# A change to a kernel

A Trainium2 kernel in raw Bass. Each change is traced through the code before it is run; then its result is given, and at the end why.

## The inputs

From the reference program:

~~~python
D_MODEL = 1024
BATCH = 1
SEQ = 512
DEPTH = 2
HEAD_DIM = 64
ROT_DIM = HEAD_DIM // 4
ROPE_THETA = 500000.0
A_HEADS = (D_MODEL // 2) // (2 * HEAD_DIM)
B_HEADS = (D_MODEL // 2) // HEAD_DIM
KV_LORA = D_MODEL // 4
IDX_HEADS = 4
IDX_DIM = 64
TOPK_MAX = 256
QBLOCK = 128
C_WIDTH = D_MODEL // 2
CONV_W = 3
POOL_WINDOWS = (2, 4, 8, 16)
POOL_WIDTH = D_MODEL // 2
POOL_GROUP = POOL_WIDTH // len(POOL_WINDOWS)
MEM_LEN = 256
X_HEADS = 4
X_HEAD_DIM = D_MODEL // 8
D_FF = 4 * D_MODEL
EPS = 1e-6
N_EVEN = (DEPTH + 1) // 2
N_ODD = DEPTH // 2
EVEN_SPLITS = (A_HEADS * 2 * HEAD_DIM, A_HEADS * 2 * HEAD_DIM, A_HEADS * 2 * HEAD_DIM,
               B_HEADS * HEAD_DIM, KV_LORA, IDX_HEADS * IDX_DIM, IDX_DIM, IDX_HEADS)
EVEN_IN = sum(EVEN_SPLITS)
ODD_SPLITS = (C_WIDTH, C_WIDTH, C_WIDTH, POOL_WIDTH)
ODD_IN = sum(ODD_SPLITS)
DEPTH_2 = 1
CHUNK = 64
D_MIX = D_MODEL
GROUP_W = D_MIX // 4
SB_HEADS = 4
SB_HEAD_DIM = GROUP_W // SB_HEADS
SB_BLOCK = 128
RG_BLOCKS = 4
def setup_inputs(seed=0):
    out = dict(first_inputs(seed))
    for name, value in second_inputs(seed + 1).items():
        if name != "x":
            out[name + "_2"] = value
    return out
def setup_inputs(seed=0):
    import zlib
    import numpy as np
    out = dict(_drawn_inputs(seed))
    spreads = {}
    factors = {'g_xattn': 4.033,
     'gq_x': 4.012,
     'gk_x': 3.884,
     'gq_b': 3.889,
     'gk_b': 3.334,
     'norm_ffn_g_2': 2.744}
    for name, (base, spread) in spreads.items():
        noise = np.random.default_rng([zlib.crc32(name.encode()), seed]).standard_normal(out[name].shape)
        drawn = base * np.exp(spread * noise) if base else spread * noise
        out[name] = __import__('jax').numpy.asarray(drawn.astype(out[name].dtype))
    for name, factor in factors.items():
        out[name] = (out[name] * factor).astype(out[name].dtype)
    return out
~~~

## The kernel

This version passes the check below. Parts that the changes do not touch are left out, as marked.

~~~python
from contextlib import ExitStack
import concourse.bass as bass
from concourse import mybir
ALU = mybir.AluOpType
ACT = mybir.ActivationFunctionType
AX = mybir.AxisListType.X
F32 = mybir.dt.float32
I32 = mybir.dt.int32
U32 = mybir.dt.uint32
F32R = mybir.dt.float32r
BF16 = mybir.dt.bfloat16
P = 128
D = 1024
S = 512
KT = D // P
TT = S // P
# ... lines 17 to 27 left out
        self.sem = k.ctx.enter_context(k.nc.semaphore(name))
        self.base = 0
    def at(self, n):
        return self.base + n
# ... lines 32 to 35 left out
        self.sem = k.ctx.enter_context(k.nc.semaphore(name))
        self.count = 0
    def step(self, eng, ins):
        self.count += 1
        ins.then_inc(self.sem, 1)
        eng.wait_ge(self.sem, self.count)
# ... lines 42 to 65 left out
class Core:
    def __init__(self, nc, ctx, ins, out):
        self.nc, self.ctx, self.ins, self.out = nc, ctx, ins, out
# ... lines 69 to 72 left out
        self.ident = self.sb("ident", [P, P])
# ... lines 74 to 76 left out
        self.eps = self.sb("eps", [P, 1])
        self.psum = ctx.enter_context(nc.psum_tensor("psum", [P, 8, 512], F32))
# ... lines 79 to 84 left out
        self.input_rounded = Signal(self, "input_rounded")
        self.input_split = Signal(self, "input_split")
        self.bank_full = Signal(self, "bank_full")
        self.bank_free = Signal(self, "bank_free")
        self.small_loaded = Signal(self, "small_loaded")
# ... lines 90 to 93 left out
        self.turned = Signal(self, "turned")
        self.turned_even = Signal(self, "turned_even")
        self.turned_odd = Signal(self, "turned_odd")
        self.squares = Signal(self, "squares")
        self.roots = Signal(self, "roots")
# ... lines 99 to 110 left out
        self.pool_made = Signal(self, "pool_made")
# ... lines 112 to 121 left out
    def sb(self, name, shape, dtype=F32, ctx=None):
        self.tensors += 1
        return (ctx or self.ctx).enter_context(self.nc.sbuf_tensor(f"{name}_{self.tensors}", shape, dtype))
    def col(self, name, i, n=1):
        r, at = self.place[name]
        return self.cols[:, r, at + i:at + i + n]
# ... lines 128 to 160 left out
        at = 0
# ... lines 162 to 180 left out
    for at in (512, 1536, 1024):
# ... lines 182 to 190 left out
    for at, width in SECOND_UNITS:
# ... lines 192 to 327 left out
def norm_and_turn(k, x, tiles, gain, dst, y=None):
# ... lines 329 to 379 left out
def attention_products(k, pe, units, probs, attnT, comps):
    n = len(units)
    def scores(u):
# ... lines 383 to 385 left out
        for c in range(comps):
            last = un["mask"] is None
            ins = pe.matmul(score_bank(k, units, u, c), un["q"][c], un["k"][c], start=True, stop=last)
            if not last:
                ident, mask, col0 = un["mask"]
# ... lines 391 to 436 left out
def attention(k, units, scale, neg_lambda=None, probs=None):
    n = len(units)
    comps = 2 if neg_lambda is not None else 1
    with ExitStack() as ctx:
# ... lines 441 to 447 left out
        with k.block() as block:
# ... lines 449 to 487 left out
            def _(act):
                for u in range(n):
# ... lines 490 to 492 left out
                    for c in range(comps):
                        act.activation(probs[:, u % 2, c, 0:units[u]["keys"]], score_bank(k, units, u, c), ACT.Exp,
                                       bias=neg[:, u % 2, c:c + 1], scale=scale,
# ... lines 496 to 501 left out
def dense_bank(k, pe, products, width, n, ring, split=False):
# ... lines 503 to 513 left out
class TileNorm:
    TURNED = 6
    def __init__(self, k, ctx, gain, dst, first=()):
# ... lines 517 to 552 left out
    def save_even(self, dve, t):
        k = self.k
        dve.wait_ge(k.turned.sem, k.turned.at(2 * t + 1))
        _, dst, gain = self.tiles[t]
# ... lines 557 to 559 left out
    def save_odd(self, act, t):
        k = self.k
        act.wait_ge(k.turned.sem, k.turned.at(2 * t + 2))
        _, dst, gain = self.tiles[t]
# ... lines 564 to 572 left out
def out_and_norm(k, mixT, ktiles, gain, dst, memT=None):
# ... lines 574 to 788 left out
def heads_norm(k, groups):
    with ExitStack() as ctx:
# ... lines 791 to 797 left out
        def squares(g):
# ... lines 799 to 854 left out
    ins, nc = k.ins, k.nc
# ... lines 856 to 863 left out
        at = 0
# ... lines 865 to 877 left out
    ins, nc = k.ins, k.nc
# ... lines 879 to 1005 left out
class CrossAttention:
# ... lines 1007 to 1016 left out
        def at(name, shape, dtype, offset):
            return k.nc.alloc_sbuf_tensor_at(f"cross{i}_{name}", shape, dtype, offset=start + offset)
# ... lines 1019 to 1039 left out
        at = 2 + 2 * (h % 2)
# ... lines 1041 to 1043 left out
    def project(self, pe, n, products, split_from=None):
        k = self.k
        bank = k.psum[:, n, :]
        for i, (lhsT, rhs) in enumerate(products):
            if split_from is not None:
                pe.wait_ge(k.input_split.sem, k.input_split.at(split_from + i + 1))
# ... lines 1050 to 1061 left out
    def sum_squares(self, pe):
        k = self.k
        pe.wait_ge(k.turned_even.sem, k.turned_even.at(self.MT))
        pe.wait_ge(k.squares.sem, k.squares.at(self.MT + 4))
# ... lines 1066 to 1101 left out
    def products(self, pe, u):
        k, MT = self.k, self.MT
        pe.wait_ge(k.unit_split.sem, u + 1)
        for t, (products, _) in enumerate(token_banks(k, u, self.memory, tiles=MT)):
            self.project(pe, t, products, 0 if t == 0 else None)
        pe.wait_ge(k.unit_split.sem, u + 2)
        for h, (products, _) in enumerate(feature_banks(k, u + 1, self.tokens)):
            self.project(pe, MT + h, products, KT if h == 0 else None)
            if h == 2:
                self.turn_keys(pe)
        pe.wait_ge(k.unit_split.sem, u + 3)
        of_values = [products for products, _ in token_banks(k, u + 2, self.memory, tiles=MT)]
        self.project(pe, MT + 4, of_values[0])
        self.sum_squares(pe)
        self.scores(pe, 0)
        self.scores(pe, 1)
        self.project(pe, MT + 5, of_values[1])
        for h in range(4):
            self.turn_probs(pe, h)
            if h + 2 < 4:
                self.scores(pe, h + 2)
            self.values(pe, h)
    def save_query(self, act, h):
# ... lines 1125 to 1127 left out
        act.activation(self.sq[:, h, :], k.psum[:, self.MT + h, :], ACT.Square).then_inc(k.squares.sem, 1)
    def exponents(self, act, h):
# ... lines 1130 to 1133 left out
        for t in range(TT):
            n = h * TT + t
            ins = act.activation(self.probs[:, h % 2, t, :], self.score_banks(h)[:, t, :], ACT.Exp,
                                 bias=self.neg[:, h % 2, t:t + 1], scale=self.factor_q[:, n:n + 1],
                                 accum_out=self.sums[:, h % 2, t:t + 1])
        ins.then_inc(k.probs_ready.sem, 1)
    def save_turned_first(self, act, h):
# ... lines 1141 to 1144 left out
        act.activation(self.probsT[:, h % 2, 0, :], k.psum[:, 0, :], ACT.Copy).then_inc(k.turned_odd.sem, 1)
# ... lines 1146 to 1149 left out
    def on_scalar(self, act, u):
        k, MT = self.k, self.MT
        for c in range(KT):
            act.activation(self.memory.high[:, c], self.memory.whole[:, c], ACT.Copy, scale=self.gain[:, c:c + 1])\
               .then_inc(k.input_rounded.sem, 1)
        k.round_unit(act, u + 1)
        for c in range(KT):
            self.tokens[:, c].round(act).then_inc(k.input_rounded.sem, 1)
        for t in range(MT):
            act.wait_ge(k.dve_made.sem, k.dve_made.at(t + 1))
            act.activation(self.sq[:, t, :], self.kk[:, t, :], ACT.Square).then_inc(k.squares.sem, 1)
        act.wait_ge(k.dve_made.sem, k.dve_made.at(MT + 1))
        act.activation(self.rms_k[:, :, :], self.ss_k[:, :, :], ACT.Sqrt, bias=k.eps[:, 0:1], scale=1.0 / P)\
           .then_inc(k.roots.sem, 1)
# ... lines 1164 to 1168 left out
        act.activation(self.rms_q[:, :], k.psum[:, self.SUMS, 0:4 * TT], ACT.Sqrt, bias=k.eps[:, 0:1], scale=1.0 / P)\
           .then_inc(k.roots.sem, 1)
# ... lines 1171 to 1209 left out
    def on_vector(self, dve, u):
        k, MT = self.k, self.MT
        for c in range(KT):
            dve.wait_ge(k.input_rounded.sem, k.input_rounded.at(c + 1))
            dve.scalar_tensor_tensor(out=self.memory.low[:, c], in0=self.memory.whole[:, c], scalar=self.gain[:, c:c + 1],
                                     in1=self.memory.high[:, c].bitcast(F32), op0=ALU.mult, op1=ALU.subtract)\
               .then_inc(k.input_split.sem, 1)
        k.rest_of_unit(dve, u + 1)
        for c in range(KT):
            dve.wait_ge(k.input_rounded.sem, k.input_rounded.at(KT + c + 1))
            self.tokens[:, c].rest(dve).then_inc(k.input_split.sem, 1)
# ... lines 1221 to 1223 left out
        for t in range(MT):
            dve.wait_ge(k.squares.sem, k.squares.at(t + 1))
            ins = dve.reduce_sum(self.ss_k[:, t, :], self.sq[:, t, :].rearrange("p (h w) -> p h w", w=P), AX)
        ins.then_inc(k.dve_made.sem, 1)
        dve.wait_ge(k.roots.sem, k.roots.at(1))
# ... lines 1229 to 1234 left out
        for t in range(MT):
            dve.wait_ge(k.turned.sem, k.turned.at(t + 1))
            dve.tensor_scalar(self.kT[:, :, t * P:(t + 1) * P], k.psum[:, t, :].rearrange("p (h w) -> p h w", w=P),
                              self.gk, None, ALU.mult).then_inc(k.turned_even.sem, 1)
        self.save_values(dve, 0)
        dve.wait_ge(k.roots.sem, k.roots.at(2))
# ... lines 1241 to 1266 left out
        ins = k.unit(u)[:, c].rest(dve)
# ... lines 1268 to 1338 left out
def even_projections(k, ctx, proj, kvb, unselected, lam):
# ... lines 1340 to 1368 left out
    def squares(t):
# ... lines 1370 to 1372 left out
    with k.block() as block:
# ... lines 1374 to 1424 left out
        def _(act):
            def evacuate(n, dst):
                act.wait_ge(k.bank_full.sem, k.bank_full.at(n + 1))
                act.activation(dst, bank(n, dst.shape[-1]), ACT.Copy).then_inc(k.bank_free.sem, 1)
# ... lines 1429 to 1435 left out
            def root_heads(g):
                act.wait_ge(E.summed, g + 1)
                act.activation(ss[:, g], ss[:, g], ACT.Sqrt, bias=k.eps[:, 0:1], scale=1.0 / 64).then_inc(E.rooted, 1)
# ... lines 1439 to 1444 left out
            for c in range(KT):
                act.activation(tokens.high[:, c], k.psum[:, c, :], ACT.Copy, scale=g_mix[:, c:c + 1])\
                   .then_inc(k.input_rounded.sem, 1)
# ... lines 1448 to 1511 left out
        def _(dve):
# ... lines 1513 to 1540 left out
            def invert_heads(g):
                dve.wait_ge(E.rooted, g + 1)
                dve.reciprocal(ss[:, g], ss[:, g]).then_inc(E.inverse, 1)
            k.rest_of_unit(dve, index_u)
            for c in range(KT):
                dve.wait_ge(k.input_rounded.sem, k.input_rounded.at(c + 1))
                dve.scalar_tensor_tensor(out=tokens.low[:, c], in0=k.psum[:, c, :], scalar=g_mix[:, c:c + 1],
                                         in1=tokens.high[:, c].bitcast(F32), op0=ALU.mult, op1=ALU.subtract)\
                   .then_inc(k.input_split.sem, 1)
# ... lines 1550 to 1631 left out
def even_mixer(k, held):
    with ExitStack() as ctx:
# ... lines 1634 to 1654 left out
        with k.block() as block:
            @block.sync
            def _(sp):
                sp.dma_start(k.x[:, :, :], k.ins["x"][0].rearrange("(t p) d -> p t d", p=P))\
                  .then_inc(k.small_loaded.sem, 16)
# ... lines 1660 to 1663 left out
    with k.block() as block:
        @block.vector
        def _(dve):
            dve.wait_ge(k.small_loaded.sem, k.small_loaded.at(16))
# ... lines 1668 to 1679 left out
def even_attention(k, a_tensors, b_tensors, unselected):
    AHEAD, TURNED, OUT = 3, 6, 7
# ... lines 1682 to 1687 left out
    with ExitStack() as ctx:
# ... lines 1689 to 1693 left out
        scored, negmax, probs_ready, inverse, scaled, mixed, turned, copied, out_ready, out_saved = (
            ctx.enter_context(k.nc.semaphore(f"pair_{what}"))
            for what in ("scored", "negmax", "probs_ready", "inverse", "scaled", "mixed", "turned", "copied",
                         "out_ready", "out_saved"))
# ... lines 1698 to 1711 left out
        with k.block() as block:
# ... lines 1713 to 1759 left out
            def _(act):
                def exponents(u):
# ... lines 1762 to 1764 left out
                    for c in range(2):
                        act.activation(probs[:, u % AHEAD, c, 0:units[u].keys], score_banks(u)[:, c, :], ACT.Exp,
                                       bias=neg[:, u % AHEAD, c:c + 1], accum_out=sums[:, u % AHEAD, c:c + 1])\
# ... lines 1768 to 1787 left out
            def _(dve):
# ... lines 1789 to 1791 left out
                def invert(u):
                    dve.wait_ge(probs_ready, 2 * u + 2)
                    dve.reciprocal(inv[:, u % 8, :], sums[:, u % AHEAD, :]).then_inc(inverse, 1)
# ... lines 1795 to 1826 left out
def odd_mixer(k, held):
    PAD, BANKS, POOLED = 16, 6, 6
    u = k.consumed
    with ExitStack() as ctx:
# ... lines 1831 to 1837 left out
        mixT = k.hT
# ... lines 1839 to 1842 left out
        with k.block() as block:
            @block.gpsimd
            def _(pool):
# ... lines 1846 to 1852 left out
                ins.then_inc(k.pool_made.sem, 1)
            @block.sync
            def _(sp):
                sp.dma_start(wp[:, :, :], k.ins["w_pool"][0].rearrange("g c d -> c g d"))\
                  .then_inc(k.small_loaded.sem, 16)
# ... lines 1858 to 1860 left out
            def _(pe):
                for j in range(4):
                    pe.wait_ge(k.unit_split.sem, u + j + 1)
                    for b, (products, width) in enumerate(feature_banks(k, u + j, tokens)):
                        dense_bank(k, pe, products, width, 4 * j + b, BANKS, j == 0 and b == 0)
                        if j == 1:
                            if b == 0:
                                pe.wait_ge(k.small_loaded.sem, k.small_loaded.at(16))
# ... lines 1869 to 1874 left out
            def _(act):
                for c in range(KT):
                    tokens[:, c].round(act).then_inc(k.input_rounded.sem, 1)
                k.round_unit(act, u + 1)
                k.round_unit(act, u + 2)
                for g in range(4):
                    act.wait_ge(product_ready, g + 1)
                    act.activation(mixT[:, 4 + g, :], k.psum[:, POOLED + g % 2, :], ACT.Copy,
                                   scale=k.col("pool_scale", g)).then_inc(product_saved, 1)
# ... lines 1884 to 1886 left out
            def _(dve):
                def pool_windows(g):
                    src = zd[:, g, :]
                    for r in range(g + 1):
                        dst = sums[:, r % 2, :]
# ... lines 1892 to 1909 left out
                for c in range(KT):
                    dve.wait_ge(k.input_rounded.sem, k.input_rounded.at(c + 1))
                    tokens[:, c].rest(dve).then_inc(k.input_split.sem, 1)
                dve.wait_ge(k.pool_made.sem, k.pool_made.at(1))
                for j in range(4):
                    k.rest_of_unit(dve, u + j + 1)
                    for b in range(4):
# ... lines 1917 to 1930 left out
                        else:
                            dve.tensor_tensor(mixT[:, b, :], bank, conv[:, b, :], ALU.mult).then_inc(k.bank_free.sem, 1)
# ... lines 1933 to 1947 left out
def stick_breaking(k, qT, kT, v, o, late, gain, dst):
# ... lines 1949 to 1951 left out
    with ExitStack() as ctx:
# ... lines 1953 to 1955 left out
        ident = k.sb("stick_ident", [P, P], BF16, ctx=ctx)
# ... lines 1957 to 1969 left out
        turned = k.attn_turned
# ... lines 1971 to 1977 left out
        before = [2 * sum(un.keys for un in units[:u]) for u in range(n)]
# ... lines 1979 to 1987 left out
        with k.block() as block:
# ... lines 1989 to 2031 left out
            def _(act):
# ... lines 2033 to 2040 left out
                for u in range(n):
                    act.wait_ge(powers.sem, powers.at(u + 1))
                    act.activation(s[u], s[u], ACT.Ln, bias=1.0).then_inc(logs.sem, 1)
# ... lines 2044 to 2067 left out
                act.activation(rms[:, :], ss[:, :], ACT.Sqrt, bias=k.eps[:, 0:1], scale=1.0 / 256)\
                   .then_inc(k.roots.sem, 1)
                act.wait_ge(k.turned.sem, k.turned.at(2))
                act.activation(dst[:, 1, :], k.psum[:, 1, :], ACT.Copy, scale=gain[:, 1:2]).then_inc(k.turned_odd.sem, 1)
# ... lines 2072 to 2077 left out
            def _(dve):
                k.dve.step(dve, dve.memset(zeros[:, :], 0.0))
                dve.tensor_copy(strict[:, :], k.strict[:, :])
                dve.tensor_copy(ident[:, :], k.ident[:, :]).then_inc(masks.sem, 1)
# ... lines 2082 to 2101 left out
                dve.wait_ge(k.roots.sem, k.roots.at(1))
# ... lines 2103 to 2106 left out
                dve.tensor_scalar(dst[:, 0, :], k.psum[:, 0, :], gain[:, 0:1], None, ALU.mult)\
                   .then_inc(k.turned_even.sem, 1)
# ... lines 2109 to 2131 left out
        ins = dve.scalar_tensor_tensor(out=out[:, back:], in0=bank[:, 0:S - back],
                                       scalar=k.col(weight, tiles * (3 - back) + c), in1=out[:, back:], op0=ALU.mult,
                                       op1=ALU.add)
# ... lines 2135 to 2147 left out
def feature_norm(k, o, group, width, gain, dst, sq, rms, factor=None):
    per_tile = 1 if width == 2 * P else 2 * P // width
    n = TT * per_tile
    roots = rms[:, 0, 0:n]
    spread = sq if per_tile > 1 else sq[:, 0:1, :]
    with k.block() as block:
# ... lines 2154 to 2177 left out
        def _(pe):
            pe.wait_ge(k.dve_made.sem, k.dve_made.at(1))
            for t in range(TT):
                for c in range(2):
                    squares = sq[:, c, t * P:(t + 1) * P]
# ... lines 2183 to 2204 left out
def second_projection(k, I):
    RING_BANKS, SIDE = 6, 6
    u = k.consumed
    with ExitStack() as ctx:
# ... lines 2209 to 2211 left out
        xc, a, mult, th = (k.hT[:, 2 * i:2 * i + 2, :] for i in range(4))
# ... lines 2213 to 2219 left out
        gate, rec, xbc, dt = I.rg_g, I.rg_x, I.xbc, I.dt
# ... lines 2221 to 2227 left out
        before = [sum(len(x) for x in banks[:j]) for j in range(len(banks) + 1)]
# ... lines 2229 to 2235 left out
        def bank_of(j, b):
            n = before[j] + b
            products, width = banks[j][b]
# ... lines 2239 to 2241 left out
        with k.block() as block:
            @block.gpsimd
            def _(pool):
                pool.memset(wbd, 0.0).then_inc(k.pool_made.sem, 1)
            @block.sync
            def _(sp):
                k.load_unit(sp, u + 2)
                sp.dma_start(I.small[:, 0:1], k.ins["m2_dt_bias_2"][0].unsqueeze(1)).then_inc(k.small_loaded.sem, 16)
                sp.wait_ge(k.pool_made.sem, k.pool_made.at(1))
                for i, name in enumerate(("rg_wa_2", "rg_wx_2")):
                    for c in range(2):
                        for n in range(2):
                            at = slice(64 * n, 64 * n + 64)
                            sp.dma_start(wbd[at, i, c, at], k.ins[name][0, 2 * c + n]).then_inc(k.small_loaded.sem, 16)
# ... lines 2256 to 2258 left out
            def _(pe):
                def gates(i):
                    if i == 0:
                        pe.wait_ge(k.bank_free.sem, saved(0, 1))
                        pe.wait_ge(k.small_loaded.sem, k.small_loaded.at(16 * 9))
# ... lines 2264 to 2269 left out
                for j in range(len(banks)):
                    pe.wait_ge(k.unit_split.sem, u + j + 1)
                    for b, (products, width) in enumerate(banks[j]):
# ... lines 2273 to 2276 left out
                        for i, (lhsT, rhs) in enumerate(products):
                            if i >= split:
                                split = i + 1
                                pe.wait_ge(k.input_split.sem, k.input_split.at(split))
# ... lines 2281 to 2288 left out
            def _(act):
                for c in range(KT):
                    tokens[:, c].round(act).then_inc(k.input_rounded.sem, 1)
# ... lines 2292 to 2309 left out
                def silu(c):
                    j, b = (1, c) if c < 4 else (2, c - 4)
                    act.wait_ge(k.bank_free.sem, saved(j, b))
                    act.activation(sig[c], xbc[:, c, :], ACT.Sigmoid).then_inc(silu_made.sem, 1)
# ... lines 2314 to 2327 left out
                act.activation(mult, mult, ACT.Sqrt, scale=-1.0).then_inc(factor_root.sem, 1)
# ... lines 2329 to 2341 left out
            def _(dve):
# ... lines 2343 to 2365 left out
                for c in range(KT):
                    dve.wait_ge(k.input_rounded.sem, k.input_rounded.at(c + 1))
                    tokens[:, c].rest(dve).then_inc(k.input_split.sem, 1)
# ... lines 2369 to 2372 left out
                dve.wait_ge(k.input_split.sem, k.input_split.at(KT))
# ... lines 2374 to 2405 left out
                dve.wait_ge(k.small_loaded.sem, k.small_loaded.at(16 * 9))
                dve.tensor_scalar(dt[:, :], full(2, 2), I.small[:, 0:1], None, ALU.add).then_inc(k.bank_free.sem, 1)
# ... lines 2408 to 2450 left out
BLOCK = 16
BLOCKS_T = P // BLOCK
def hgrn2(k, q, f, v, g, dst, scratch):
# ... lines 2454 to 2458 left out
    turned = Signal(k, "hg_turned")
# ... lines 2460 to 2470 left out
    with ExitStack() as ctx:
        key, prefix, suffix = scratch
        pair = k.sb("hg_pair", [P, P], ctx=ctx)
# ... lines 2474 to 2478 left out
        inner_f = early[:, 2 * S:].rearrange("p (c s) -> p c s", c=2)
# ... lines 2480 to 2486 left out
        steps = [(d, c) for d in range(BLOCK) for c in range(2)]
# ... lines 2488 to 2499 left out
        with k.block() as block:
            @block.gpsimd
            def _(pool):
# ... lines 2503 to 2508 left out
                pool.memset(inner_f[:, :, S:], 0.0)
# ... lines 2510 to 2516 left out
                for i in range(2, n):
                    d, c = steps[i]
# ... lines 2519 to 2525 left out
            def _(dve):
                dve.tensor_scalar(key[:, :, :], f[:, :, :], -1.0, 1.0, ALU.mult, ALU.add).then_inc(inputs_ready.sem, 1)
                dve.wait_ge(masks_ready.sem, masks_ready.at(1))
                k.dve.step(dve, dve.tensor_copy(inner_f[:, :, 0:S], f[:, :, :]))
                starts = [x.rearrange("p c (b l) -> p c b l", l=BLOCK)[:, :, :, 0:1]
                          for x in (inner_f[:, :, 0:S], first_f[:, :, :], f[:, :, :])]
# ... lines 2532 to 2534 left out
                for c in range(2):
                    dve.tensor_tensor_scan(suffix[:, c, ::-1], inner_f[:, c, S:0:-1], ends[:, ::-1], 0.0,
                                           ALU.mult, ALU.add)
                    ins = dve.tensor_tensor_scan(prefix[:, c, :], inner_f[:, c, 0:S], first_f[:, c, :], 0.0,
# ... lines 2539 to 2541 left out
                def pair_of(i):
                    d, c = steps[i]
# ... lines 2544 to 2549 left out
                def part_of(i):
                    d, c = steps[i]
# ... lines 2552 to 2576 left out
                k.dve.step(dve, dve.tensor_copy(whole, prefix.rearrange("p c (b l) -> p c b l", l=BLOCK)[:, :, :, BLOCK - 1]))
                dve.tensor_tensor(prefix, prefix, q[:, :, :], ALU.mult).then_inc(decayed.sem, 1)
# ... lines 2579 to 2585 left out
            def _(pe):
                def turn_in(source, bank):
                    for t in range(TT):
                        for c in range(2):
                            ins = pe.transpose(k.psum[:, bank + t // 2, (t % 2) * 256 + c * P:(t % 2) * 256 + (c + 1) * P],
                                               source[:, c, t * P:(t + 1) * P], k.ident[:, :])
# ... lines 2592 to 2610 left out
                def add_part(i):
                    d, c = steps[i]
                    pe.wait_ge(part_ready.sem, part_ready.at(i + 1))
                    pe.matmul(blocks(k.psum[:, c, :])[:, :, d:], k.ident[:, :], ring(parts, i), start=(d == 0),
                              stop=False, skip_group_check=True).then_inc(part_added.sem, 1)
                def carry_in(b):
                    pe.wait_ge(state_ready.sem, state_ready.at(2 * b))
                    for c in range(2):
                        for h in range(2):
                            rows = slice(64 * h, 64 * h + 64)
                            ins = pe.matmul(k.psum[rows, c, b * BLOCK:(b + 1) * BLOCK], states[rows, c, b % STATES, :],
                                            prefix[rows, c, b * BLOCK:(b + 1) * BLOCK], start=False,
# ... lines 2623 to 2644 left out
            def _(act):
# ... lines 2646 to 2662 left out
                    act.activation(keyT[:, 2 * half:2 * half + 2, :], k.psum[:, 2 + half, :].rearrange("p (t e) -> p t e", t=2),
                                   ACT.Copy).then_inc(turned_saved.sem, 1)
                for t in range(1, TT):
                    mask(t)
                act.wait_ge(carried.sem, carried.at(NB - 1))
# ... lines 2668 to 2675 stand in the diff
    spread, spread_saved, scored = k.roots, k.rstd, k.attn_ready
    masked, decayed, weighted = k.scores_ready, k.probs_ready, k.dve_made
    with ExitStack() as ctx:
        gate = k.sb("m2_gate", [P, TT, 256], ctx=ctx)
        four = k.sb("m2_four", [4, 3, S], ctx=ctx)
        small = k.sb("m2_rate", [4, 2], ctx=ctx)
        sel = k.sb("m2_sel", [4, 4, P], ctx=ctx)
        dtcs = k.sb("m2_dt_cs", [P, 3, TT, 4], ctx=ctx)
        xs = k.sb("m2_xs", [P, TT, 256], ctx=ctx)
        xd = k.sb("m2_xd", [P, TT, 256], ctx=ctx)
# ... lines 2686 to 2691 stand in the diff
        def score(h, t):
            bank = SCORES[h // 2] + (0, 1, 2, 1)[t]
            at = 3 * P if t == 3 else 0
            return k.psum[:, bank, at:at + S - t * P]
        def out_bank(h):
            return k.psum[:, h % 2, 0:TT * 64]
# ... lines 2698 to 2703 stand in the diff
            @block.sync
            def _(sp):
                sp.dma_start(small[:, 0:1], k.ins["m2_a_log_2"][0].unsqueeze(1)).then_inc(k.small_loaded.sem, 16)
                sp.wait_ge(k.small_loaded.sem, k.small_loaded.at(16))
                sp.dma_start(skip[:, :], k.ins["m2_d_2"][0].partition_broadcast(P)).then_inc(k.small_loaded.sem, 16)
                sp.wait_ge(k.small_loaded.sem, k.small_loaded.at(32))
            @block.tensor
            def _(pe):
# ... lines 2712 to 2715 left out
                def products(h):
                    pe.wait_ge(weighted.sem, weighted.at(h + 1))
                    if h == 0:
                        pe.wait_ge(small_saved.sem, small_saved.at(1))
                    elif h == 1:
                        pe.wait_ge(spread_saved.sem, spread_saved.at(4))
                    else:
                        pe.wait_ge(k.out_saved.sem, k.out_saved.at(h - 1))
                    for t in range(TT):
                        for s in range(t + 1):
                            ins = pe.matmul(out_bank(h)[:, t * 64:(t + 1) * 64], arg[h % 2][:, s, (t - s) * P:(t - s + 1) * P],
                                            xd[:, s, h * 64:(h + 1) * 64], start=(s == 0), stop=(s == t))
                    ins.then_inc(k.out_ready.sem, 1)
                for t in range(TT):
                    for c in range(2):
                        at = (t % 2) * 256 + c * P
                        ins = pe.transpose(k.psum[:, t // 2, at:at + P], xbc[:, c, t * P:(t + 1) * P], k.ident[:, :])
# ... lines 2733 to 2737 left out
                for i, a in enumerate((dt, cs)):
                    for t in range(TT):
                        at = (i * TT + t) * 4
                        ins = pe.transpose(k.psum[:, TURNED, at:at + 4], a[:, t * P:(t + 1) * P], k.ident[0:4, 0:4])
                ins.then_inc(small_turned.sem, 1)
                for h in range(4):
                    pe.matmul(k.psum[:, SPREAD[h], :], sel[:, h, :], cs, start=True, stop=True).then_inc(spread.sem, 1)
# ... lines 2745 to 2752 stand in the diff
                def exponents(h):
                    if h == 0:
                        dve.wait_ge(k.pool_made.sem, k.pool_made.at(1))
                    if h >= 2:
                        dve.wait_ge(k.out_ready.sem, k.out_ready.at(h - 1))
# ... lines 2758 to 2770 left out
                def save(h):
                    dve.wait_ge(k.out_ready.sem, k.out_ready.at(h + 1))
                    cols = slice(h * 64, (h + 1) * 64)
                    y = out_bank(h).rearrange("p (t e) -> p t e", t=TT)
                    dve.scalar_tensor_tensor(out=out[:, :, cols], in0=xs[:, :, cols], scalar=skip[:, h:h + 1], in1=y,
# ... lines 2776 to 2781 stand in the diff
                dve.wait_ge(z_gate.sem, z_gate.at(1))
                step(dve.tensor_tensor(gate[:, :, :], gate[:, :, :], z, ALU.mult))
                dve.wait_ge(small_turned.sem, small_turned.at(1))
                dve.tensor_copy(dtcs[:, 0:2, :, :], k.psum[:, TURNED, 0:32].rearrange("p (i t h) -> p i t h", i=2, t=TT))\
                   .then_inc(small_saved.sem, 1)
# ... lines 2787 to 2791 left out
                for h in range(4):
                    cols = slice(h * 64, (h + 1) * 64)
                    ins = dve.tensor_tensor(xd[:, :, cols], xs[:, :, cols],
                                            dtcs[:, 0, :, h:h + 1].broadcast_to([P, TT, 64]), ALU.mult)
# ... lines 2796 to 2798 left out
                dve.wait_ge(k.small_loaded.sem, k.small_loaded.at(32))
                exponents(2)
                save(0)
                weights(2)
                exponents(3)
# ... lines 2804 to 2812 stand in the diff
                act.wait_ge(k.small_loaded.sem, k.small_loaded.at(16))
                act.activation(small[:, 1:2], small[:, 0:1], ACT.Exp).then_inc(rate_ready.sem, 1)
                for half in range(2):
                    act.wait_ge(xs_turned.sem, xs_turned.at(half + 1))
                    act.activation(xs[:, 2 * half:2 * half + 2, :], k.psum[:, half, :].rearrange("p (t e) -> p t e", t=2),
# ... lines 2818 to 2823 left out
                for h in range(4):
                    act.wait_ge(masked.sem, masked.at(h + 1))
                    diagonal = arg[h % 2][:, :, 0:P]
                    act.activation(diagonal, diagonal, ACT.Exp)
                    for s in range(TT - 1):
# ... lines 2829 to 2838 stand in the diff
        I = SecondInputs()
        I.sb_o = k.sb("sb_o", [P, TT, 256], ctx=ctx)
        I.rg_x = k.sb("rg_x", [P, 2, S], ctx=ctx)
        I.rg_g = k.sb("rg_g", [P, 2, S], ctx=ctx)
        I.hg = k.sb("hg_qfvg", [P, 8, S], ctx=ctx)
        I.z = k.sb("m2_z", [P, TT, 256], ctx=ctx)
        I.xbc = k.sb("m2_xbc", [P, 6, S], ctx=ctx)
        I.dt = k.sb("m2_dt", [4, S], ctx=ctx)
        I.small = k.sb("m2_dt_bias", [4, 1], ctx=ctx)
        I.bounds = k.sb("hg_bounds", [P, 3, 2], ctx=ctx)
        inner = ctx.enter_context(ExitStack())
        I.sb_qk = k.sb("sb_qk", [P, 4, S], ctx=inner)
        I.sb_v = k.sb("sb_v", [P, TT, 256], ctx=inner)
        second_projection(k, I)
        mixT, hg, sb_o = k.hT, I.hg, I.sb_o
        stick_breaking(k, I.sb_qk[:, 0:2, :], I.sb_qk[:, 2:4, :], I.sb_v, sb_o[:, :, :],
                       mixT[:, :, :].rearrange("p c s -> p (c s)"), k.col("sb_norm_g_2", 0, 2), mixT[:, 0:2, :])
        inner.close()
        with ExitStack() as norm:
            squares, roots = (k.sb(name, [P, 2, S], ctx=norm) for name in ("rg_squares", "rg_roots"))
# ... lines 2859 to 2865 stand in the diff
FF = 1024
ROUNDS = S // P
MOST_EXTRA = 4 * S // P - 1
BLOCKS = EXPERTS + MOST_EXTRA
HALF = P // 2
NOT_CHOSEN = -4096.0
PER_EXPERT = 6
class Experts:
# ... lines 2874 to 2904 left out
    def make_bias(self, dve, e, par):
        T = self.tables
        dve.tensor_copy(T.bias_ones[:, par, :], T.bias_pick[:, bass.ds(e, 1)].broadcast_to([P, P]))\
           .then_inc(self.bias_ready, 1)
    def save_gather(self, dve, n, half, par):
        k, T = self.k, self.tables
        for b in range(2):
            dve.wait_ge(self.gathered, 2 * n + b + 1)
            f = 4 * half + 2 * b
            gain = T.gain[:, f:f + 2].unsqueeze(2).broadcast_to([P, 2, 2 * P])
# ... lines 2915 to 2976 left out
        for pair in range(2):
# ... lines 2978 to 2992 left out
        for pair in range(2):
# ... lines 2994 to 3005 left out
    def turn_act_half(self, pe, j):
        k, T = self.k, self.tables
        pe.wait_ge(self.act_ready, 4 * j + 4)
        for i in range(4):
            ins = pe.transpose(k.psum[:, 4, i * P:(i + 1) * P], T.act[:, i * P:(i + 1) * P], k.ident[:, :])
# ... lines 3011 to 3047 left out
        for pair in range(2):
# ... lines 3049 to 3053 left out
        turned = k.psum[:, 4, :].rearrange("p (pair h g s) -> p pair g h s", pair=2, h=2, g=2)
        home = T.actT[:, :, :].rearrange("p (pair g h) s -> p pair g h s", pair=2, g=2)
        ins = act.activation(home[:, 0, :, :, 0:HALF], turned[:, 0], ACT.Copy)
# ... lines 3057 to 3211 left out
        for pair in range(2):
# ... lines 3213 to 3229 left out
        for pair in range(2):
# ... lines 3231 to 3302 left out
class Extras:
    NC = (ROUNDS - 1) * EXPERTS
    def __init__(self, k, T, ctx):
# ... lines 3306 to 3313 left out
        spare = k.head_gain[:, :, :].rearrange("p a b -> p (a b)")
# ... lines 3315 to 3326 left out
        step = lambda ins: k.dve.step(dve, ins)
# ... lines 3328 to 3356 left out
        step = lambda ins: k.dve.step(dve, ins)
# ... lines 3358 to 3365 left out
        step = lambda ins: k.dve.step(dve, ins)
# ... lines 3367 to 3398 left out
            def step(i, b, j, first, last):
                if last and b == PER_ROUND - 1:
                    return
                for n in range(PER_EXPERT):
                    E.unit_used(sp, j, n, not (first and b == 0))
                    sp.dma_start(ring_view(k, n), expert_unit(k, PER_ROUND * i + b + 1, n)).then_inc(E.loaded[n], 16)
# ... lines 3405 to 3416 left out
            def step(i, b, j, first, last):
                half = is_half(pe, j)
                h = b % 2
                pair = (PER_ROUND // 2) * i + b // 2
                xg = T.xg[:, b // 2, :, h * P:(h + 1) * P]
                ahead = not (last and b >= 2)
                parted = not (first and b == 0)
                with pe.If(half):
                    E.wait_for_up(pe, j, 2 * pair + 2)
                    E.up_half(pe, j, wait_unit_of(i, b), xg, h, parted)
                with pe.Else():
                    E.wait_for_up(pe, j, 2 * pair + 2)
                    (E.up_parted if parted else E.up)(pe, j, wait_unit_of(i, b), xg, h)
                if ahead:
                    E.gather(pe, pair + 1, j + 2, h, 0, saved=2 * (j + 1) + 1)
                with pe.If(half):
                    E.turn_act_half(pe, j)
                with pe.Else():
                    if parted:
                        E.down_and_turn_parted(pe, j)
                    else:
                        E.turn_act(pe, j)
                if ahead:
                    E.gather(pe, pair + 1, j + 2, h, 1, saved=2 * (j + 1) + 2)
                with pe.If(half):
                    E.down_half(pe, j, wait_unit_of(i, b), h, parted)
                with pe.Else():
                    if parted:
                        E.down_parted(pe, j, h)
                    else:
                        E.down(pe, j, wait_unit_of(i, b), h)
# ... lines 3448 to 3454 left out
            def step(i, b, j, first, last):
                parted = not (first and b == 0)
                xg = T.xg[:, b // 2, :, (b % 2) * P:(b % 2 + 1) * P]
                with dve.If(is_half(dve, j)):
                    E.activate_half(dve, j, 0)
                    E.activate_half(dve, j, 1)
                    if parted:
                        E.count_half(dve, j)
                with dve.Else():
                    if parted:
                        E.activate_parted(dve, j, xg)
                    else:
                        for n in range(4):
                            E.activate(dve, j, n)
                if not (last and b >= 2):
                    E.save_gather(dve, j + 2, b % 2, 1 - b // 2)
                if not (first and b == 0) and not (last and b == PER_ROUND - 1):
                    E.make_bias(dve, j + 1, (b + 1) % 2)
                if b % 2 == 1 and not (last and b >= 1):
                    E.make_sel(dve, (PER_ROUND // 2) * i + b // 2 + 2)
                if first and b == 0:
                    for t in range(TT):
                        extras.fill(dve, t)
                    extras.filled = k.dve.count
                if first:
                    extras.find_rows(dve, b)
# ... lines 3481 to 3491 left out
            def step(i, b, j, first, last):
                parted = not (first and b == 0)
                xg = T.xg[:, b // 2, :, (b % 2) * P:(b % 2 + 1) * P]
                pair = (PER_ROUND // 2) * i + b // 2
                if first and b == 1:
                    act.wait_ge(k.stored.sem, k.stored.at(16))
                    act.wait_ge(k.dve.sem, extras.filled)
                with act.If(is_half(act, j)):
                    E.sigmoids_half(act, j)
                    E.save_act_half(act, j, parted)
                    E.save_down_half(act, j, j)
                with act.Else():
                    if parted:
                        E.act_parted(act, j, xg, 2 * pair + 2, 16 * (PER_ROUND * i + b + 1))
                    else:
                        E.sigmoids(act, j)
                        E.save_act(act, j)
                    E.save_down(act, j, j)
            in_rounds(act, step)
    k.stored.passed(16)
def extra_blocks(k, E, T, base):
    place = T.place
    T.place = place[:, :, EXPERTS:BLOCKS]
    with k.block() as block:
# ... lines 3516 to 3530 left out
        def _(sp):
# ... lines 3532 to 3538 left out
            sp.dma_start(k.x[:, :, :], k.x_rows).then_inc(k.small_loaded.sem, 16)
# ... lines 3540 to 3592 left out
def out_norm_and_route(k, T, base):
    BANKS, LOGITS, PLACES, COUNTS = 5, 5, 3, 4
    u = k.consumed
    with ExitStack() as ctx:
# ... lines 3597 to 3607 left out
        before = k.sb("before", [P, P], ctx=ctx)
# ... lines 3609 to 3622 left out
        with k.block() as block:
            @block.gpsimd
            def _(pool):
                pool.memset(up_bias, 0.0)
                pool.memset(down_bias, 0.0).then_inc(k.pool_made.sem, 1)
# ... lines 3628 to 3636 left out
                pool.memset(T.place[:, :, EXPERTS:BLOCKS], NOT_CHOSEN).then_inc(k.pool_made.sem, 1)
                pool.wait_ge(k.pool_made.sem, k.pool_made.at(2))
# ... lines 3639 to 3648 left out
            def _(sp):
                k.load_unit(sp, u + 2)
                sp.wait_ge(k.pool_made.sem, k.pool_made.at(1))
# ... lines 3652 to 3654 left out
                sp.dma_start(wr[:, :, :], k.ins["router_w_2"][0].rearrange("(k p) e -> p k e", p=P))\
                  .then_inc(k.small_loaded.sem, 16)
                sp.dma_start(br[:, :], k.ins["router_b_2"][0].partition_broadcast(P)).then_inc(k.small_loaded.sem, 16)
# ... lines 3658 to 3665 left out
            def _(pe):
                def route(t):
                    if t == 0:
                        pe.wait_ge(k.small_loaded.sem, k.small_loaded.at(32))
                    else:
                        pe.wait_ge(logits_saved, t)
                    pe.wait_ge(k.turned_even.sem, k.turned_even.at(t + 1))
                    pe.wait_ge(k.turned_odd.sem, k.turned_odd.at(t + 1))
# ... lines 3674 to 3677 left out
                def count(t):
                    pe.wait_ge(choice_ready, t + 1)
                    if t == 0:
                        pe.wait_ge(k.pool_made.sem, k.pool_made.at(2))
# ... lines 3682 to 3702 left out
            def _(act):
                for c in range(KT):
                    mix[:, c].round(act).then_inc(k.input_rounded.sem, 1)
# ... lines 3706 to 3730 left out
            def _(dve):
# ... lines 3732 to 3737 left out
                def choose(t):
                    dve.wait_ge(routed, t + 1)
                    if t == 0:
                        dve.wait_ge(k.small_loaded.sem, k.small_loaded.at(32))
                        dve.wait_ge(k.pool_made.sem, k.pool_made.at(2))
# ... lines 3743 to 3756 left out
                for c in range(KT):
                    dve.wait_ge(k.input_rounded.sem, k.input_rounded.at(c + 1))
                    mix[:, c].rest(dve).then_inc(k.input_split.sem, 1)
                pick = T.bias_pick[:, :]
                for n, (unit, t, half, (products, width)) in enumerate(banks):
                    if t == 0:
                        k.rest_of_unit(dve, unit + 1)
                    if n == 1:
                        step(dve.tensor_tensor(pick, k.ident[:, thirds[0]], k.ident[:, thirds[1]], ALU.add))
                        dve.tensor_tensor(pick, pick, k.ident[:, thirds[2]], ALU.add).then_inc(picked, 1)
# ... lines 3767 to 3804 left out
def combine_and_finish(k, T, base):
    with ExitStack() as ctx:
# ... lines 3807 to 3816 left out
        with k.block() as block:
# ... lines 3818 to 3826 left out
            def _(dve):
                def scale(t):
                    dve.wait_ge(k.roots.sem, k.roots.at(t + 1))
                    dve.reciprocal(rstd[:, t:t + 1], rms[:, t:t + 1]).then_inc(k.rstd.sem, 1)
# ... lines 3831 to 3833 left out
                dve.wait_ge(k.small_loaded.sem, k.small_loaded.at(32))
# ... lines 3835 to 3844 left out
            def _(act):
                for t in range(TT):
                    act.wait_ge(combined, 4 * t + 4)
                    act.activation(y[:, t, :], k.x[:, t, :], ACT.Square, accum_out=ss[:, t:t + 1])\
                       .then_inc(k.squares.sem, 1)
                    act.wait_ge(k.squares.sem, k.squares.at(t + 1))
                    act.activation(rms[:, t:t + 1], ss[:, t:t + 1], ACT.Sqrt, bias=k.eps[:, 0:1], scale=1.0 / D)\
                       .then_inc(k.roots.sem, 1)
            @block.sync
            def _(sp):
                sp.dma_start(gain[:, :], k.ins["final_norm_g_2"].partition_broadcast(P))\
                  .then_inc(k.small_loaded.sem, 16)
# ... lines 3857 to 3880 left out
    arrays, ins = {}, {}
# ... lines 3882 to 3884 left out
        ins[name] = nc.dram_tensor(f"in_{name}", a.shape, mybir.dt.from_np(a.dtype), kind="ExternalInput").ap()
# ... lines 3886 to 3889 left out
~~~

## The check

Each version is built for the chip and then run in the instruction-level simulator with its race detector on. The run must end, and the outputs must be finite and agree with the reference within bounds. A version can fail by a data race, a semaphore race, a deadlock, NaN or inf, wrong values, a read of memory that it has not written, or a refusal by the build. The simulator fills memory that was never written with NaN and refuses most reads of bytes that still belong to an earlier tile. The race detector takes semaphore waits and drains, with what follows from them, as order. Queue order serves between TensorE's matmuls and transposes, except in the row-tile case below; on another engine it does not order a compute instruction's write after an earlier compute instruction's read, whatever the distance. It also counts as data races, when nothing orders them, two engines on one PSUM bank and 32-partition quadrant, reads included; two matmuls from different row tiles of one tiling mode into one bank and quadrant; and two Pool instructions in which different Q7 cores both read or both write the same 16 partitions, the cores being counted from each operand's start partition. A wait on an engine's compute instruction covers its earlier compute instructions. Most reads of SBUF or PSUM bytes last written under another tensor's name are refused, padding included.

## Change 1, to the kernel above

~~~diff
--- before.py
+++ after.py
@@ -2668,8 +2668,7 @@
                 act.wait_ge(part_added.sem, part_added.at(n))
                 for c in range(2):
                     act.activation(dst[:, c, :], k.psum[:, c, :], ACT.Copy).then_inc(o_saved.sem, 1)
-        feature_norm(k, dst, pair[:, ::64], 64, "hg_norm_g_2", dst, inner_f[:, :, 0:S], prefix, factor=g[:, :, :])
-def mamba2(k, z, xbc, dt, out, spare):
+def mamba2(k, z, xbc, dt, out, spare, steps, steps_gate):
     TURNED, SPREAD, SCORES = 0, (5, 6, 7, 1), (2, 5)
     rate_ready, xs_turned, xs_saved, z_gate = k.act_made, k.pe_made, k.attnT_ready, k.squares
     cs_ready, small_turned, small_saved = k.negmax_ready, k.attn_turned, k.normalised
@@ -2686,6 +2685,12 @@
         skip = k.sb("m2_skip", [P, 4], ctx=ctx)
         later = k.sb("m2_later", [P, P], ctx=ctx)
         cs_all = k.sb("m2_cs_all", [P, 4, S], ctx=ctx)
+        squares = k.sb("hg_squares", [P, 2, S], ctx=ctx)
+        halves = k.sb("hg_halves", [P, 2], ctx=ctx)
+        roots = k.sb("hg_norm_roots", [P, TT, 2, 2], ctx=ctx)
+        steps_gain = k.col("hg_norm_g_2", 0, 2)
+        halves_made, steps_squared, steps_summed, steps_rooted, roots_spread = (
+            k.turned, k.turned_even, k.turned_odd, k.input_rounded, k.input_split)
         e, cs, zero = (four[:, i, :] for i in range(3))
         arg = [spare[:, TT * i:TT * i + TT, :] for i in range(2)]
         B, C = (xbc[:, 2:4, :], xbc[:, 4:6, :])
@@ -2698,6 +2703,10 @@
         with k.block() as block:
             @block.gpsimd
             def _(pool):
+                k.pool.step(pool, pool.memset(halves[:, :], 0.0))
+                k.pool.step(pool, pool.memset(halves[0:64, 0:1], 1.0))
+                pool.memset(halves[64:128, 1:2], 1.0).then_inc(halves_made.sem, 1)
+                pool.wait_ge(halves_made.sem, halves_made.at(1))
                 k.pool.step(pool, pool.memset(later[:, :], 0.0))
                 pool.affine_select(out=later[:, :], in_=later[:, :], compare_op=ALU.is_ge, fill=MASKED, base=0,
                                    pattern=[[1, P]], channel_multiplier=-1).then_inc(k.pool_made.sem, 1)
@@ -2745,8 +2754,23 @@
                 products(0)
                 pe.wait_ge(spread_saved.sem, spread_saved.at(3))
                 scores(1)
-                for h in range(1, 4):
-                    products(h)
+                products(1)
+                pe.wait_ge(halves_made.sem, halves_made.at(1))
+                pe.wait_ge(steps_squared.sem, steps_squared.at(1))
+                for t in range(TT):
+                    for c in range(2):
+                        at = (2 * t + c) * 2
+                        ins = pe.matmul(k.psum[:, 2, at:at + 2], squares[:, c, t * P:(t + 1) * P], halves[:, :],
+                                        start=True, stop=True)
+                ins.then_inc(steps_summed.sem, 1)
+                products(2)
+                products(3)
+                for c in range(2):
+                    pe.wait_ge(roots_spread.sem, roots_spread.at(c + 1))
+                    for t in range(TT):
+                        ins = pe.matmul(k.psum[:, 3 + c, t * P:(t + 1) * P], squares[:, c, t * P:(t + 1) * P],
+                                        k.ident[:, :], start=True, stop=True)
+                    ins.then_inc(steps_summed.sem, 1)
             @block.vector
             def _(dve):
                 step = lambda ins: k.dve.step(dve, ins)
@@ -2776,6 +2800,12 @@
                                              op0=ALU.mult, op1=ALU.add).then_inc(k.out_saved.sem, 1)
                 dve.memset(zero, 0.0)
                 step(dve.tensor_copy(sel[:, :, :], k.ident[0:4, 0:4].unsqueeze(2).broadcast_to([4, 4, P])))
+                dve.tensor_tensor(squares[:, :, :], steps, steps, ALU.mult).then_inc(steps_squared.sem, 1)
+                dve.wait_ge(steps_squared.sem, steps_squared.at(1))
+                for c in range(2):
+                    ins = dve.scalar_tensor_tensor(out=steps[:, c, :], in0=steps[:, c, :], scalar=steps_gain[:, c:c + 1],
+                                                   in1=steps_gate[:, c, :], op0=ALU.mult, op1=ALU.mult)
+                step(ins)
                 dve.wait_ge(rate_ready.sem, rate_ready.at(1))
                 step(dve.tensor_scalar(e, dt, small[:, 1:2], -1.0, ALU.mult, ALU.mult))
                 dve.tensor_tensor_scan(cs, e, zero, 0.0, ALU.add, ALU.add).then_inc(cs_ready.sem, 1)
@@ -2804,9 +2834,18 @@
                 save(1)
                 weights(3)
                 save(2)
+                dve.wait_ge(steps_rooted.sem, steps_rooted.at(1))
+                step(dve.reciprocal(roots[:, :, :, :], roots[:, :, :, :]))
+                for c in range(2):
+                    dve.tensor_copy(squares[:, c, :].rearrange("p (t h d) -> p t h d", t=TT, h=2),
+                                    roots[:, :, c, :].unsqueeze(3).broadcast_to([P, TT, 2, 64])).then_inc(roots_spread.sem, 1)
                 save(3)
                 dve.wait_ge(k.out_saved.sem, k.out_saved.at(4))
                 step(dve.tensor_tensor(out, out, gate[:, :, :], ALU.mult))
+                for c in range(2):
+                    dve.wait_ge(steps_summed.sem, steps_summed.at(c + 2))
+                    ins = dve.tensor_tensor(steps[:, c, :], steps[:, c, :], k.psum[:, 3 + c, :], ALU.mult)
+                step(ins)
             @block.scalar
             def _(act):
                 act.activation(gate[:, :, :], z, ACT.Sigmoid).then_inc(z_gate.sem, 1)
@@ -2829,10 +2868,14 @@
                         ins = act.activation(arg[h % 2][:, s, P:S - s * P], cs_all[:, h, (s + 1) * P:], ACT.Exp,
                                              bias=dtcs[:, 2, s, h:h + 1])
                     ins.then_inc(decayed.sem, 1)
+                act.wait_ge(steps_summed.sem, steps_summed.at(1))
+                act.activation(roots[:, :, :, :], k.psum[:, 2, 0:4 * TT].rearrange("p (t c h) -> p t c h", t=TT, c=2),
+                               ACT.Sqrt, bias=k.eps[:, 0:1], scale=1.0 / 64).then_inc(steps_rooted.sem, 1)
         for signal, count in ((rate_ready, 1), (xs_turned, 2), (xs_saved, 2), (z_gate, 1), (cs_ready, 1),
                               (small_turned, 1), (small_saved, 2), (spread, 4), (spread_saved, 4), (scored, 2),
                               (masked, 4), (decayed, 4), (weighted, 4), (k.out_ready, 4), (k.out_saved, 4),
-                              (k.pool_made, 1), (k.small_loaded, 32)):
+                              (k.pool_made, 1), (k.small_loaded, 32), (halves_made, 1), (steps_squared, 1),
+                              (steps_summed, 3), (steps_rooted, 1), (roots_spread, 2)):
             signal.passed(count)
 def second_mixer(k):
     with ExitStack() as ctx:
@@ -2859,7 +2902,7 @@
             feature_norm(k, I.rg_x, k.ones[:, 0:1], 256, "rg_norm_g_2", mixT[:, 2:4, :], squares, roots)
         scratch = [sb_o[:, :, :].rearrange("p (c t) d -> p c (t d)", c=2), I.rg_g[:, :, :], I.rg_x[:, :, :]]
         hgrn2(k, hg[:, 0:2, :], hg[:, 2:4, :], hg[:, 4:6, :], hg[:, 6:8, :], mixT[:, 4:6, :], scratch)
-        mamba2(k, I.z[:, :, :], I.xbc, I.dt[:, :], sb_o[:, :, :], hg)
+        mamba2(k, I.z[:, :, :], I.xbc, I.dt[:, :], sb_o[:, :, :], hg, mixT[:, 4:6, :], hg[:, 6:8, :])
         heads_norm(k, [(by_head(sb_o[:, :, :], P), by_head(sb_o[:, :, :], P), None)])
         turn(k, [([sb_o[:, t, c * P:(c + 1) * P] for t in range(TT)], mixT[:, 6 + c, :], k.col("m2_norm_g_2", c))
                  for c in range(2)])
~~~

### Trace

1. Hunks in order.
- H1: removes the `feature_norm` call that ended `hgrn2`; `mamba2` gains `steps`, `steps_gate`.
- H2: new SBUF tensors `squares` [P,2,512], `halves` [P,2], `roots` [P,4,2,2]; `steps_gain`; five signals aliased to `k.turned`, `k.turned_even`, `k.turned_odd`, `k.input_rounded`, `k.input_split`.
- H3: Pool fills `halves`, increments `halves_made`, waits on it.
- H4: PE, after `products(1)`, 8 matmuls into bank 2 columns 0:16; after `products(3)`, 8 matmuls into banks 3 and 4.
- H5: DVE writes `squares`, then scales `steps` by gain and gate.
- H6: DVE reciprocal of `roots`, broadcast into `squares`; final multiply of `steps` by banks 3 and 4.
- H7: ACT Sqrt from bank 2 into `roots`.
- H8: `passed` counts.
- H9: `steps = mixT[:, 4:6, :]`, `steps_gate = hg[:, 6:8, :]`, `spare = hg`.

2. Aliasing of the gate. `arg = [spare[:, TT * i:TT * i + TT, :] ...]` gives `arg[0] = hg[:, 0:4]` and `arg[1] = hg[:, 4:8]`, so `steps_gate` is `arg[1][:, 2:4]`. Can `arg[1]` be overwritten before the gate is read? H5 reads the gate at the top of the DVE stream and ends in `step(ins)`, which increments and waits, covering both c. The `exponents` calls come later on DVE. ACT writes `arg[h % 2]` only after `act.wait_ge(masked.sem, masked.at(h + 1))`. The increment of `masked` is in lines left out. No printed line puts a write of `arg[1]` ahead of `step(ins)`.

3. H5 neighbours. `squares = steps*steps` is followed by `dve.wait_ge(steps_squared...at(1))` before `steps` is overwritten, which closes that write after read. `steps` was last written by ACT in `hgrn2` under `k.hT`, the same tensor; ordering across blocks lies in `k.block()`, left out. The squares are taken before gain and gate, as a norm followed by a factor requires. All operands are SBUF starting at partition 0.

4. H3. The full memset is stepped, then `halves[0:64, 0:1]` is stepped, then `halves[64:128, 1:2]` increments `halves_made` and Pool waits on it before `later`. Every pair of Pool instructions has a wait between them, so the Q7 core rule finds no unordered pair. All 128×2 elements are written before PE's `wait_ge(halves_made...)`.

5. Semaphore counts. `halves_made` 1, `steps_squared` 1, `steps_rooted` 1, `roots_spread` 2 (one per c), `steps_summed` 1 + 2 = 3; all agree with H8. None of the five aliases appears among the other names bound in `mamba2`. `steps_summed` is incremented by PE alone; ACT waits for 1, DVE for 2 and 3. The removed block took its own waits and `passed` counts with it.

6. Bank map from `score(h, t)`, `SCORES = (2, 5)`. Heads 0 and 1: t=0 is bank 2 columns 0:512; t=1 bank 3, 0:384; t=2 bank 4, 0:256; t=3 bank 3, 384:512. Heads 2 and 3: banks 5, 6, 7, 6. `out_bank(h)` is bank 0 or 1. `SPREAD` uses 5, 6, 7, 1.

7. Are the first scores dead when bank 2 is overwritten? `products(1)` begins with `pe.wait_ge(weighted.sem, weighted.at(2))`, and the new matmuls follow it on PE. `weighted` is `k.dve_made`; the body of `weights` is left out. `products(h)` consumes `arg[h % 2]` on that wait, which places the reads of `score(0, ·)` and `score(1, ·)` before count 2. Heads 2 and 3 read banks 5 to 7 only. The same wait precedes the writes to banks 3 and 4. This wait closes the question for all three banks.

8. First matmul group. t=0,c=0 writes columns 0:2; t=0,c=1 2:4; t=2,c=0 8:10; t=3,c=1 14:16. lhsT is [128 features, 128 tokens], rhs [128, 2], output [128 tokens, 2]. Column h sums the 64 features of half h. The Trainium skill, page "PSUM — Partial Sum Buffer", states that a first-flagged matmul clears the written bits of the bank and leaves the data; each matmul here has `start=True, stop=True` and nothing accumulates, so earlier columns survive. Index `(2t + c)*2 + h` matches `"p (t c h)"` with 4·TT = 16 columns. All use 128 rows, one row tile.

9. ACT Sqrt. It waits on `steps_summed.at(1)`, carried by the last of the 8 matmuls; the Trainium skill, page "TensorE: Matmul & The Clock Gate", states matmuls finish in program order. During this read PE writes banks 0 and 1 and DVE reads 0, 1, 5 to 7, so bank 2 has one user. Scale 1/64 matches the width 64 of the removed call. With `eps` the root is positive and the reciprocal finite.

10. Deadlock check. ACT reaches the Sqrt after h=3, needing `masked.at(4)` from DVE's work around `exponents(3)`, which needs `out_ready.at(2)` from `products(1)`. Behind `products(1)`, the 8 matmuls need only early Pool and DVE work. `products(2)` needs `weighted.at(3)` and `out_saved.at(1)`; `products(3)` needs `weighted.at(4)` and `out_saved.at(2)`; all are issued before `save(2)`. DVE then waits for `steps_rooted`, available by then, and increments `roots_spread`. `save(3)` needs `products(3)`, which precedes PE's wait on `roots_spread`. No cycle forms.

11. Reuse of `squares`. DVE overwrites it after `steps_rooted`, which follows `steps_summed.at(1)`, which follows PE's reads. It also follows DVE's own first write through `steps_squared`. The reciprocal in place is stepped before the copies read `roots`. The two copies write disjoint c. Shapes: output [P,4,2,64], input `roots[:, :, c, :]` [P,4,2] broadcast to [P,4,2,64].

12. Second group. `squares[token, c, t*128 + h*64 + d]` holds 1/rms of token p of tile t. As lhsT [tokens, features] against `k.ident`, the output is [features, tokens] in bank 3+c, columns t*128; t=0 gives 0:128, t=3 gives 384:512, exactly one bank. This is the layout of `steps[:, c, :]`. c=0 waits for `roots_spread` 1, c=1 for 2.

13. Final multiply. c=0 waits for count 2 and reads bank 3 while PE can only be writing bank 4; c=1 waits for 3. One PSUM input per instruction is legal. `steps` was last written under H5's `step(ins)`. The closing `step(ins)` precedes the block end, and the following `heads_norm` and `turn` touch `sb_o` and `mixT[:, 6:8]`.

14. Space. Growth per partition is 4096 + 8 + 64 = 4168 bytes. Printed tensors of `mamba2` before the change: 4096 + 6144 + 8 + 2048 + 192 + 4096 + 4096 + 16 + 512 + 8192 = 29400 bytes. The resident allocations are left out, so the total cannot be formed.

15. Weighing. No printed line gives a race, a cycle or a wrong value. The riskiest new access is the overwrite of bank 2 while scores might still be read, closed by `pe.wait_ge(weighted.sem, weighted.at(h + 1))` at h=1; next is the gate read inside `arg[1]`, closed by `step(ins)`. SBUF space stays unsummed. The forecast is a pass.

Verdict before the run: it passes the check (chance of passing: 80 in 100).

### Result

The version passed the check.

## Why change 1 passed

A near version failed with a data race:

~~~text
RaceCondition: Serialization hazard (Pool instruction with Q7 core 0 writing SBUF partitions 64-79 then Pool instruction with Q7 core 4 writing SBUF partitions 64-79): the earlier instruction is Pool instruction #144 and engine Pool is only synchronized with Pool instructions through #143 when the current instruction issues; two Q7 cores both reading, or both writing, the same 16 SBUF partitions at the same time can corrupt data and hang the Pool engine (seen on trn2 hardware). Make the Pool engine wait for the earlier instruction's completion before it issues the current one.
Earlier instruction:
[cut]
~~~

From that version to this one:

~~~diff
--- before.py
+++ after.py
@@ -2704,8 +2704,8 @@
             @block.gpsimd
             def _(pool):
-                pool.memset(halves[:, :], 0.0).then_inc(halves_made.sem, 1)
-                pool.wait_ge(halves_made.sem, halves_made.at(1))
+                k.pool.step(pool, pool.memset(halves[:, :], 0.0))
                 k.pool.step(pool, pool.memset(halves[0:64, 0:1], 1.0))
                 pool.memset(halves[64:128, 1:2], 1.0).then_inc(halves_made.sem, 1)
+                pool.wait_ge(halves_made.sem, halves_made.at(1))
                 k.pool.step(pool, pool.memset(later[:, :], 0.0))
                 pool.affine_select(out=later[:, :], in_=later[:, :], compare_op=ALU.is_ge, fill=MASKED, base=0,
@@ -2756,5 +2756,5 @@
                 scores(1)
                 products(1)
-                pe.wait_ge(halves_made.sem, halves_made.at(2))
+                pe.wait_ge(halves_made.sem, halves_made.at(1))
                 pe.wait_ge(steps_squared.sem, steps_squared.at(1))
                 for t in range(TT):
@@ -2875,5 +2875,5 @@
                               (small_turned, 1), (small_saved, 2), (spread, 4), (spread_saved, 4), (scored, 2),
                               (masked, 4), (decayed, 4), (weighted, 4), (k.out_ready, 4), (k.out_saved, 4),
-                              (k.pool_made, 1), (k.small_loaded, 32), (halves_made, 2), (steps_squared, 1),
+                              (k.pool_made, 1), (k.small_loaded, 32), (halves_made, 1), (steps_squared, 1),
                               (steps_summed, 3), (steps_rooted, 1), (roots_spread, 2)):
             signal.passed(count)
~~~

The easiest place to break was the new Pool prologue. `pool.memset(halves[64:128, 1:2], 1.0)` starts at partition 64, so, with cores counted from the operand's start partition, core 0 writes partitions 64-79. The next Pool instruction, `pool.memset(later[:, :], 0.0)`, starts at partition 0, where core 4 writes 64-79 (4 × 16 = 64). The check's rule, repeated in the message, forbids two different cores writing the same 16 partitions unordered, even in different tensors.

The line that keeps it right is `pool.wait_ge(halves_made.sem, halves_made.at(1))` between the two memsets. The near version's only such Pool wait stood after the zero fill, so no Pool wait stood between the third memset and the `later` memset. The message names core 0 then core 4 on partitions 64-79, with Pool synchronized through #143 and #144 open; #144 is likely the third memset and the current instruction likely the `later` memset.

The message says the hazard was seen on trn2 hardware. The simulator pass settles nothing about the chip (not run).

The trace in hindsight. Step 4 decided it: it found a wait between every pair of Pool instructions, including the one before `later`, though it did not count the cores (0 and 4 on partitions 64-79).

Steps 2, 3 and 7 rested on left-out lines: the increment of `masked`, the ordering across `k.block()`, and the body of `weights` behind `weighted.at(2)`. Step 10 also leaned on the left-out `weights` and part of `exponents`. The pass settles these for the checker: no race on `arg[1]`, `steps` or banks 2 to 4, and no deadlock. It also settles step 14: the added 4168 bytes per partition fit.

To carry over. When a Pool instruction whose operand starts at a partition other than 0 is added, check that Pool itself waits for its completion, or drains, before the next Pool instruction that reads (if that operand is read) or writes (if it is written) those partitions from another start partition, even in another tensor. An increment that only another engine waits on does not by itself give that order.
